# A change to a kernel

A Trainium2 kernel in raw Bass. Each change is traced through the code before it is run; then its result is given, and at the end why.

## The inputs

From the reference program:

~~~python
D_MODEL = 1024
BATCH = 1
SEQ = 256
DEPTH = 1
DEC_BATCH = 8
DEC_SEQ = 1
PAST_LEN = 2048
PAGE_SIZE = 128
N_META = 16
RET_HEADS = 4
RET_DK = 128
RET_DV = 256
RET_QK = RET_HEADS * RET_DK
RET_V = RET_HEADS * RET_DV
CHUNK = 128
LEAD_PAD = (-N_META) % CHUNK
ROPE_BASE = 10000.0
POOL_WINDOWS = (2, 4, 8, 16)
POOL_GROUPS = 4
POOL_GROUP_DIM = D_MODEL // 8
POOL_WIDTH = POOL_GROUPS * POOL_GROUP_DIM
POOL_BUF = max(POOL_WINDOWS) - 1
N_EXPERTS = 32
TOP_K = 4
D_FF = D_MODEL
SWIGLU_LIMIT = 7.0
SWIGLU_ALPHA = 1.702
MOE_BLOCK = 128
EPS = 1e-6
IN_WIDTHS = (RET_QK, RET_QK, RET_V, RET_V, POOL_WIDTH, D_MODEL, D_MODEL)
IN_TOTAL = sum(IN_WIDTHS)
IN_SPLITS = tuple(int(s) for s in np.cumsum(IN_WIDTHS)[:-1])
kernel_name = "gated_retention_pool_moe_step"
_drawn_inputs = setup_inputs
def setup_inputs(seed: int = 0) -> dict:
    key = jax.random.key(seed)
    ks = jax.random.split(key, 24)
    f32 = jnp.float32
    nrm = lambda k, shape, s: jax.random.normal(k, shape, f32) * s
    return {
        "x_prompt": nrm(ks[0], (BATCH, SEQ, D_MODEL), 1.0),
        "x_sample": nrm(ks[1], (DEC_BATCH, DEC_SEQ, D_MODEL), 1.0),
        "state_ret": nrm(ks[2], (DEPTH, DEC_BATCH, RET_HEADS, RET_DK, RET_DV), 0.5),
        "state_pool": nrm(ks[3], (DEPTH, DEC_BATCH, POOL_BUF, POOL_WIDTH), 1.0),
        "meta_tokens": nrm(ks[4], (N_META, D_MODEL), 1.0),
        "norm_mix": 1.0 + nrm(ks[5], (DEPTH, D_MODEL), 0.05),
        "w_in": nrm(ks[6], (DEPTH, D_MODEL, IN_TOTAL), D_MODEL ** -0.5),
        "ret_gn": 1.0 + nrm(ks[7], (DEPTH, RET_V), 0.05),
        "pool_w": nrm(ks[8], (DEPTH, POOL_GROUPS, POOL_GROUP_DIM, POOL_GROUP_DIM), POOL_GROUP_DIM ** -0.5),
        "pool_scale": 1.0 + nrm(ks[9], (DEPTH, POOL_WIDTH), 0.05),
        "w_ret_branch": nrm(ks[10], (DEPTH, RET_V, D_MODEL), RET_V ** -0.5),
        "w_pool_branch": nrm(ks[11], (DEPTH, POOL_WIDTH, D_MODEL), POOL_WIDTH ** -0.5),
        "w_out": nrm(ks[12], (DEPTH, D_MODEL, D_MODEL), D_MODEL ** -0.5),
        "norm_ffn": 1.0 + nrm(ks[13], (DEPTH, D_MODEL), 0.05),
        "w_router": nrm(ks[14], (DEPTH, D_MODEL, N_EXPERTS), D_MODEL ** -0.5),
        "b_router": nrm(ks[15], (DEPTH, N_EXPERTS), 0.01),
        "w_gate_up": nrm(ks[16], (DEPTH, N_EXPERTS, D_MODEL, 2 * D_FF), D_MODEL ** -0.5),
        "b_gate_up": nrm(ks[17], (DEPTH, N_EXPERTS, 2 * D_FF), 0.02),
        "w_down": nrm(ks[18], (DEPTH, N_EXPERTS, D_FF, D_MODEL), D_FF ** -0.5),
        "b_down": nrm(ks[19], (DEPTH, N_EXPERTS, D_MODEL), 0.02),
        "norm_final": 1.0 + nrm(ks[20], (D_MODEL,), 0.05),
    }
def setup_inputs(seed=0):
    import zlib
    import numpy as np
    out = dict(_drawn_inputs(seed))
    spreads = {}
    factors = {'b_gate_up': 5.648, 'b_down': 6.54}
    for name, (base, spread) in spreads.items():
        noise = np.random.default_rng([zlib.crc32(name.encode()), seed]).standard_normal(out[name].shape)
        drawn = base * np.exp(spread * noise) if base else spread * noise
        out[name] = __import__('jax').numpy.asarray(drawn.astype(out[name].dtype))
    for name, factor in factors.items():
        out[name] = (out[name] * factor).astype(out[name].dtype)
    return out
~~~

## The kernel

This version passes the check below. Parts that the changes do not touch are left out, as marked.

~~~python
from contextlib import ExitStack
import numpy as np
import concourse.bass as bass
from concourse import mybir
F32 = mybir.dt.float32
F32R = mybir.dt.float32r
I32 = mybir.dt.int32
U32 = mybir.dt.uint32
ALU = mybir.AluOpType
ACT = mybir.ActivationFunctionType
AX = mybir.AxisListType
P = 128
D = 1024
KD = D // P
NPR, NS, NM = 256, 8, 16
NT = NPR + NS
NA = NT + NM
H, DK, DV = 4, 128, 256
PG = 4
WINDOWS = (2, 4, 8, 16)
PBUF = 15
NE = 32
TOPK = 4
CAP = 64
NPASS = -(-NT // CAP)
NPAIR = NE // 2
ALPHA, LIMIT = 1.702, 7.0
EPS = 1e-6
PAST = 2048
FAR = 4096.0
SLOT = 2048
RING = 12
STAGE = 8
HALF = SLOT // 2
ORDER = ([(0, "gu", k) for k in range(8)] + [(1, "gu", k) for k in range(2)] + [(0, "dn", k) for k in range(4)]
         + [(1, "gu", k) for k in range(2, 8)] + [(1, "dn", k) for k in range(4)])
NCH = len(ORDER)
UNITS = [(*c, h) for c in ORDER for h in range(2)]
NU = len(UNITS)
def ends_banks(u):
    return UNITS[u][1:3] == ("gu", KD - 1) or UNITS[u][1:] == ("dn", 3, 1)
SCATTER_AFTER = (3, 5, 6, 8, 9, 11, 12, 14)
COUNTED = [u for u in range(NU) if not ends_banks(u)]
LEAD = 4
AT = {(j, part, k): u for u, (j, part, k, h) in enumerate(UNITS) if h == 0}
D0_END = AT[0, "dn", 3] + 2
SWIGLU_AT = (AT[1, "gu", 0] + 4, AT[1, "dn", 0] + 4)
V0, K0, Q0, P0, G0, GA0, GB0 = 0, 8, 12, 16, 20, 28, 36
PROJ = [*range(8, 16), *range(4, 8), *range(0, 4), *range(24, 28), *range(16, 24), *range(28, 36), *range(36, 44)]
N_IN = len(PROJ)
T_POOL, T_YB, T_YA, T_OUT, T_END = 44, 48, 56, 64, 72
AUX_BANKS = {}
AUX_AFTER = {n: [] for n in range(-1, T_END)}
def _aux(after, name, banks):
    AUX_BANKS[name] = banks
    AUX_AFTER[after].append(name)
# ... lines 57 to 74 left out
AUX = [a for n in range(-1, T_END) for a in AUX_AFTER[n]]
AUX_AT = {a: i for i, a in enumerate(AUX)}
def bank_owner(i):
    last = 0
    for j in range(i):
        if set(AUX_BANKS[AUX[j]]) & set(AUX_BANKS[AUX[i]]):
            last = j + 1
    return last
CHUNKS = ([("in", n) for n in range(0, N_IN, 2)] + [("pb", c) for c in range(2)]
          + [("ret", c) for c in range(4)] + [("out", c) for c in range(4)])
MIX_SLOTS = 4
C_PB = N_IN // 2
C_RET, C_OUT = C_PB + 2, C_PB + 6
def last_tile(i):
    kind, c = CHUNKS[i]
    return {"in": c + 1, "pb": T_YB + 4 * c + 3, "ret": T_YA + 2 * c + 1, "out": T_OUT + 2 * c + 1}[kind]
ROOT_AFTER = {21: 0, 23: 1, 35: 2}
CONST = {}
# ... lines 93 to 98 left out
N_CONST = _o + (-_o) % 4
def constants():
    c = np.zeros((P, N_CONST), np.float32)
    def put(name, v):
        o, w = CONST[name]
        c[:, o:o + w] = v
# ... lines 105 to 128 left out
def log_decay():
    return np.log1p(-np.exp2(np.float32(-5.0) - np.arange(H, dtype=np.float32))).astype(np.float32)
CHUNK_DEC = [float(np.exp(np.float32(P) * g)) for g in log_decay()]
STEP_DEC = [float(np.exp(g)) for g in log_decay()]
def build(nc, ins, outs):
# ... lines 134 to 136 left out
    with ExitStack() as ctx:
        def sem(name):
            return ctx.enter_context(nc.semaphore(name))
        mixer_only = ExitStack()
        def sb(name, n, dt=F32, where=ctx):
            return where.enter_context(nc.sbuf_tensor(name, [P, n], dt))
        def msb(name, n):
            return sb(name, n, F32, mixer_only)
# ... lines 145 to 147 left out
        def slot(s):
            return ring[:, s * SLOT:(s + 1) * SLOT]
        def raw_half(u):
            o = (u // 2) % RING * SLOT + u % 2 * HALF
            return ring[:, o:o + HALF]
        def lo_half(u):
            o = (u // 2) % RING * SLOT + u % 2 * HALF
            return ring_r[:, o:o + HALF]
        early = [4 * SLOT]
        def in_ring(n):
            o = early[0]
            early[0] += n
            assert early[0] <= 8 * SLOT
            return ring[:, o:o + n]
# ... lines 162 to 173 left out
        def const(name):
            o, w = CONST[name]
            return consts[:, o:o + w]
        ident, ones = const("ident"), const("ones")
        z_T = sb("z_T", KD * NT).rearrange("p (k t) -> p k t", k=KD)
        y_T = z_T
        normed = sb("normed", 3 * D).rearrange("p (t d) -> p t d", t=3)
        params = sb("params", 28 + 16 * NE)
        norm_mix, gn_w, pool_scale, norm_ffn = (params[:, a:b] for a, b in ((0, 8), (8, 16), (16, 20), (20, 28)))
        b_gu = params[:, 28:28 + 16 * NE].rearrange("p (e m) -> p e m", e=NE)
        small = sb("small", 128)
        stats = small[:, 0:24].rearrange("p (h s) -> p h s", h=H)
        moments = small[:, 24:32].rearrange("p (h s) -> p h s", h=H)
        spread = small[:, 32:36]
        sumsq, rms, rstd = small[:, 40:43], small[:, 44:47], small[:, 48:51]
        top = small[:, 56:80].rearrange("p (t j) -> p t j", t=3)
        neg_top = small[:, 80:83]
        gate_sum, gate_rec = small[:, 84:87], small[:, 88:91]
        most = small[0:1, 92:93]
# ... lines 193 to 198 left out
        logits, expd, chosen, gates, gates_s = (route[:, a] for a in range(5))
        place = sb("place", 3 * (NE + 2)).rearrange("p (t e) -> p t e", t=3)
        tok = msb("tok", 3 * D).rearrange("p (t d) -> p t d", t=3)
        u_T = msb("u_T", KD * NA).rearrange("p (k t) -> p k t", k=KD)
        qk = msb("qk", H * NT + H * NA)
        q_T = qk[:, 0:H * NT].rearrange("p (h t) -> p h t", h=H)
        k_T = qk[:, H * NT:].rearrange("p (h t) -> p h t", h=H)
        gate_a = qk[:, 0:KD * NT].rearrange("p (k t) -> p k t", k=KD)
        xn_T = gate_a
        vk = msb("vk", 3 * D + 3 * H * DK)
        v_tok = vk[:, 0:2 * D].rearrange("p (t v) -> p t v", t=2)
        k_tok = vk[:, 2 * D:2 * D + 2 * H * DK].rearrange("p (t d) -> p t d", t=2)
# ... lines 211 to 226 left out
        w_router = msb("w_router", KD * NE).rearrange("p (k e) -> p k e", k=KD)
        b_router = msb("b_router", NE)
        squares = qk[:, D:2 * D]
        z_sq = rs[:, 0:D]
        w_ffn = rs[:, D:2 * D]
# ... lines 232 to 241 left out
        g_T = sb("g_T", 2 * NT).rearrange("p (j t) -> p j t", j=2)
        out_sq = h_raw[:, 0:D]
        psum = ctx.enter_context(nc.psum_tensor("psum", [P, 8, 512], F32))
        def banks(a, n=1):
            return psum[:, a:a + n].rearrange("p b c -> p (b c)")
        consts_in, x_in, rows_in, hist_in, misc_in, final_in = (
            sem(n) for n in ("consts_in", "x_in", "rows_in", "hist_in", "misc_in", "final_in"))
        wmix_in = [sem(f"wmix_in{s}") for s in range(MIX_SLOTS)]
        state_in = [sem(f"state_in{s}") for s in range(4)]
# ... lines 251 to 253 left out
        cleared, x_scaled, sq_done, rms_done, rstd_done = (
            sem(n) for n in ("cleared", "x_scaled", "sq_done", "rms_done", "rstd_done"))
        params_turned, params_ready, x_turned, u_ready = (
            sem(n) for n in ("params_turned", "params_ready", "x_turned", "u_ready"))
        tile_done, act_took, dve_took = sem("tile_done"), sem("act_took"), sem("dve_took")
# ... lines 259 to 261 left out
        outer_read, o_s_ready, ret_out = sem("outer_read"), sem("o_s_ready"), sem("ret_out")
        spread_ready, spread_rooted = sem("spread_ready"), sem("spread_rooted")
        zeroed = sem("zeroed")
        mix_turned, h_ready, xn_ready, xn_turned, xn_T_ready = (
            sem(n) for n in ("mix_turned", "h_ready", "xn_ready", "xn_turned", "xn_T_ready"))
        logits_done, neg_ready, exp_ready, chosen_ready, placed, pairs_ready, place_ready = (
            sem(n) for n in ("logits_done", "neg_ready", "exp_ready", "chosen_ready", "placed", "pairs_ready",
                             "place_ready"))
# ... lines 270 to 276 left out
                             "act_ready"))
        down_done, out_ready, gates_turned, g_T_ready, scattered, y_added = (
            sem(n) for n in ("down_done", "out_ready", "gates_turned", "g_T_ready", "scattered", "y_added"))
        h_turned, h_T_ready, bias_in = sem("h_turned"), sem("h_T_ready"), sem("bias_in")
        ffn_in, ffn_scaled, b_gu_in, gates_ready = (sem(n) for n in ("ffn_in", "ffn_scaled", "b_gu_in", "gates_ready"))
        y_turned, y_taken, y_sq, y_rms, y_rstd, y_ready = (
            sem(n) for n in ("y_turned", "y_taken", "y_sq", "y_rms", "y_rstd", "y_ready"))
        class Steps:
            def __init__(self, eng, s):
                self.eng, self.s, self.n, self.base = eng, s, 0, 0
            def __call__(self, ins):
                self.n += 1
                ins.then_inc(self.s, 1)
                return ins
            def wait(self):
                self.eng.wait_ge(self.s, self.n + self.base)
        def wait_taken(eng, n):
            if n < T_YB:
                eng.wait_ge(act_took, n + 1)
            elif n < T_OUT:
                eng.wait_ge(dve_took, n - T_YB + 1)
            else:
                eng.wait_ge(act_took, T_YB + n - T_OUT + 1)
        TILES = ((0, P), (P, P), (2 * P, NS))
        gu_w = ins["w_gate_up"].rearrange("l e (k p) f -> (l e) p k f", p=P)
        dn_w = ins["w_down"].rearrange("l e (k p) f -> (l e) p k f", p=P)
        def wait_used(eng, it, u):
            if u < 0:
                it, u = it - 1, u + NU
            j, part, _, h = UNITS[u]
            if ends_banks(u) and part == "gu":
                eng.wait_ge(gu_done, 4 * (2 * it + j) + 2 * h + 2)
            elif ends_banks(u):
                eng.wait_ge(down_done, 2 * (2 * it + j) + 4)
            else:
                eng.wait_ge(half_used, len(COUNTED) * it + COUNTED.index(u) + 1 + STAGE)
        def load_chunk(sp, p, i):
            j, part, k = ORDER[i]
            e, s = 2 * p + j, i % RING
            if part == "gu":
                src = gu_w[bass.ds(e, 1), :, k, :].rearrange("a p f -> p (a f)")
                sp.dma_start(slot(s), src).then_inc(expert_in[s], 16)
            else:
                src = dn_w[bass.ds(e, 1), :, 2 * k:2 * k + 2, :].rearrange("a p k f -> p (a k) f")
                sp.dma_start(slot(s).rearrange("p (k f) -> p k f", k=2), src).then_inc(expert_in[s], 16)
# ... lines 322 to 366 left out
            def pair(it, p, first=0):
                for i in range(first, NCH):
                    wait_used(sp, it, 2 * (i - RING) + 1)
                    load_chunk(sp, p, i)
# ... lines 371 to 389 left out
        def _(pool):
# ... lines 391 to 404 left out
            def only_k(b):
                if b >= 2:
                    pool.wait_ge(aux_done, AUX_AT[("outer", b - 2)] + 1)
                nc.gpsimd.tensor_scalar(k_only[0:NS, b % 2].rearrange("p h d -> p (h d)"), k_sm[0:NS, :],
                                        ident[0:NS, b:b + 1], None, ALU.mult).then_inc(k_only_ready, 1)
            def decay_state(b):
                pool.wait_ge(state_in[b % 4], 16 * (b // 4 + 1))
                for h in range(H):
                    last = nc.gpsimd.tensor_scalar(state_s[:, b % 4, h], state_s[:, b % 4, h], STEP_DEC[h], None,
                                                   ALU.mult)
                last.then_inc(state_decayed, 1)
# ... lines 416 to 440 left out
            for b in range(NS):
# ... lines 442 to 446 left out
                if 1 <= b <= 4:
                    s = b - 1
                    pool.wait_ge(state_out[s], 16)
                    pool.wait_ge(outer_read, s + 1)
                    pool.dma_start(state_s[:, s], state_ret[0, s + 4].rearrange("h d v -> d h v")).then_inc(
                        state_in[s], 16)
                if 2 <= b <= 5:
                    decay_state(b + 2)
            pool.dma_start(ret_prompt[0, 0].rearrange("h d v -> d h v"), ret_s[:, 0]).then_inc(ret_out, 16)
            pool.dma_start(pool_prompt[0, 0], p_rows[0:PBUF, :]).then_inc(stored, 16)
            pool.dma_start(pool_sample[0, :, PBUF - 1, :], p_rows[32:32 + NS, :]).then_inc(stored, 16)
            nc.gpsimd.memset(route[:, :, :, :], 0.0).then_inc(zeroed, 1)
            nc.gpsimd.memset(top_f[:, :, :], float(NE)).then_inc(zeroed, 1)
            pool.wait_ge(h_T_ready, KD)
            pool.wait_ge(chosen_ready, 1)
            pool.wait_ge(ffn_scaled, 3)
            pool.dma_start(w_final[0:NE, :], ins["b_down"].rearrange("l e d -> (l e) d")).then_inc(bias_in, 16)
            nc.gpsimd.memset(g_T[:, :, :], 0.0).then_inc(half_used, STAGE)
            nc.gpsimd.memset(out_sb[:, 0, :], 0.0).then_inc(out_ready, 2)
            pool.wait_ge(down_done, 2)
            pool.dma_start(w_final[:, :], ins["norm_final"].rearrange("(a d) -> a d", a=1).broadcast_to([P, D])).then_inc(
                final_in, 16)
        @block.tensor
        def _(pe):
# ... lines 471 to 545 left out
            def read_state(b):
                if b == 0:
                    pe.wait_ge(params_ready, 2)
                pe.wait_ge(aux_took, AUX_AT[("outer", b)] + 1)
                for h in range(H):
                    for v in range(2):
                        m = 2 * h + v
                        last = mm(psum[:, 3, m * NS + b:m * NS + b + 1], state_s[:, b % 4, h, v * P:(v + 1) * P],
                                  q_s[:, h, b:b + 1], start=True, stop=True)
                last.then_inc(outer_read, 1)
# ... lines 556 to 572 left out
            for n in range(T_END):
# ... lines 574 to 595 left out
                else:
# ... lines 597 to 603 left out
                    if n == T_OUT:
                        pe.wait_ge(dve_took, T_OUT - T_YB)
                pe.wait_ge(wmix_in[i % MIX_SLOTS], 16 * (i // MIX_SLOTS + 1))
                for k in range(nk):
                    last = mm(o[:, 0:width], w[:, k, cols:cols + P], x[:, k, 0:width], start=k == 0, stop=k == nk - 1)
                last.then_inc(tile_done, 1)
                for a in AUX_AFTER[n]:
                    aux(a)
                if 25 <= n < 25 + NS:
                    read_state(n - 25)
            for t, (c0, n) in enumerate(TILES):
                bank = (4, 6, 3)[t]
                if t == 0:
                    wait_taken(pe, T_END - 1)
                for d in range(KD):
                    o = banks(bank, 2)[0:n, d * P:(d + 1) * P] if t < 2 else psum[0:n, 3 if d < 4 else 0,
                                                                                 (d % 4) * P:(d % 4 + 1) * P]
                    last = pe.transpose(o, u_T[:, d, c0:c0 + n], ident)
                last.then_inc(mix_turned, 1)
            for k in range(KD):
                if k == 0:
                    pe.wait_ge(xn_ready, 3)
                if k >= 2:
                    pe.wait_ge(xn_T_ready, k - 1)
                for t, (c0, n) in enumerate(TILES):
                    last = pe.transpose(psum[:, 1 + k % 2, c0:c0 + n], normed[0:n, t, k * P:(k + 1) * P],
                                        ident[0:n, 0:n])
                last.then_inc(xn_turned, 1)
            pe.wait_ge(xn_T_ready, KD)
            for t, (c0, n) in enumerate(TILES):
                for k in range(KD):
                    last = mm(psum[0:n, 4, t * NE:(t + 1) * NE], xn_T[:, k, c0:c0 + n], w_router[:, k],
                              start=k == 0, stop=k == KD - 1)
            last.then_inc(logits_done, 1)
            for k in range(KD):
                if k >= 2:
                    pe.wait_ge(h_T_ready, k - 1)
                for t, (c0, n) in enumerate(TILES):
                    last = pe.transpose(psum[:, 6 + k % 2, c0:c0 + n], tok[0:n, t, k * P:(k + 1) * P],
                                        ident[0:n, 0:n])
                last.then_inc(h_turned, 1)
            pe.wait_ge(chosen_ready, 1)
            before = const("before")
            for t, (_, n) in enumerate(TILES):
                for s in range(t):
                    mm(psum[0:n, 5, t * NE:(t + 1) * NE], ones[:, 0:n], chosen[:, s], start=s == 0, stop=False)
                mm(psum[0:n, 5, t * NE:(t + 1) * NE], before[0:n, 0:n], chosen[0:n, t], start=t == 0, stop=True)
            for t, (_, n) in enumerate(TILES):
                last = mm(psum[:, 5, 3 * NE:4 * NE], ones[0:n, :], chosen[0:n, t], start=t == 0, stop=t == 2)
            last.then_inc(placed, 1)
            pe.wait_ge(gates_ready, 1)
            for t, (c0, n) in enumerate(TILES):
                last = pe.transpose(psum[0:NE, 3, c0:c0 + n], gates[0:n, t], ident[0:n, 0:n])
            last.then_inc(gates_turned, 1)
            def scatter(it, d):
                if d == 0:
                    pe.wait_ge(out_ready, 4 * it + 4)
                    pe.wait_ge(g_T_ready, 2 * it + 2)
                if d >= 2:
                    pe.wait_ge(y_added, KD * it + d - 1)
                for j in range(2):
                    last = mm(psum[:, 6 + d % 2, 0:NT], out_sb[:, j, d * P:(d + 1) * P], g_T[:, j], start=j == 0,
                              stop=j == 1)
                last.then_inc(scattered, 1)
            def gather(it):
                pe.wait_ge(one_hot_ready, it + 1)
                for k in range(KD):
                    for t, (_, n) in enumerate(TILES):
                        last = mm(psum[:, k // 4, (k % 4) * P:(k % 4 + 1) * P], normed[0:n, t, k * P:(k + 1) * P],
                                  one_hot[0:n, t].rearrange("p j c -> p (j c)"), start=t == 0, stop=t == 2)
                last.then_inc(gathered, 1)
# ... lines 675 to 698 left out
            def turn_hidden(it, j):
                e = 2 * it + j
                if j == 0:
                    pe.wait_ge(y_added, KD * it + KD)
                for m in range(16):
                    if m % 4 == 0:
                        pe.wait_ge(raw_ready, 4 * e + 1 + m // 4)
                    last = mm(psum[:, 6 + m // 8, (m % 8) * CAP:(m % 8 + 1) * CAP], h_raw[:, m * P:(m + 1) * P],
                              const("twin"), start=True, stop=True)
                    if m % 8 == 7:
                        last.then_inc(hidden_turned, 1)
# ... lines 710 to 727 left out
            gather(0)
            pe.wait_ge(bias_in, 16)
            for n in range(2):
                mm(psum[:, 4 + n], ident[0:NE, :], w_final[0:NE, n * 512:(n + 1) * 512], start=True,
                   stop=True).then_inc(down_done, 1)
            pe.wait_ge(h_T_ready, KD)
            pairs = pe.value_load(pairs_i[0:1, 0:1], min_val=NPAIR, max_val=NPAIR * NPASS)
            with pe.Fori(0, NPASS) as r:
                with pe.If(pairs > r * NPAIR):
# ... lines 737 to 746 left out
        def _(act_e):
            step = Steps(act_e, act_step)
            A = nc.scalar.activation
# ... lines 750 to 763 left out
            for n in range(T_YB):
# ... lines 765 to 792 left out
                else:
                    g = n - T_POOL
                    last = A(pooled[:, g], ps[:, 0:NT], ACT.Copy, scale=pool_scale[:, g:g + 1])
                last.then_inc(act_took, 1)
                if n in ROOT_AFTER:
                    i = ROOT_AFTER[n]
                    rows_n = NS if i == 2 else P
                    act_e.wait_ge(spread_ready, i + 1)
                    A(spread[0:rows_n], moments[0:rows_n, :, 1], ACT.Sqrt, bias=const("eps")[0:rows_n]).then_inc(
                        spread_rooted, 1)
            for n in range(T_OUT, T_END):
                act_e.wait_ge(tile_done, n + 1)
                nc.scalar.copy(u_T[:, n - T_OUT, 0:NT], psum[:, n % 3, 0:NT]).then_inc(act_took, 1)
            act_e.wait_ge(ret_out, 16)
            for t, (_, n) in enumerate(TILES):
                act_e.wait_ge(h_ready, t + 1)
                A(z_sq[0:n], tok[0:n, t], ACT.Square, accum_out=sumsq[0:n, t:t + 1]).then_inc(sq_done, 1)
                act_e.wait_ge(sq_done, t + 1)
            for t, (_, n) in enumerate(TILES):
                A(rms[0:n, t:t + 1], sumsq[0:n, t:t + 1], ACT.Sqrt, bias=const("eps")[0:n], scale=1.0 / D).then_inc(
                    rms_done, 1)
            for k in range(KD):
                act_e.wait_ge(xn_turned, k + 1)
                A(xn_T[:, k], psum[:, 1 + k % 2, 0:NT], ACT.Copy, scale=norm_ffn[:, k:k + 1]).then_inc(xn_T_ready, 1)
            act_e.wait_ge(neg_ready, 1)
            act_e.wait_ge(zeroed, 2)
            for t, (_, n) in enumerate(TILES):
                A(expd[0:n, t], logits[0:n, t], ACT.Exp, bias=neg_top[0:n, t:t + 1]).then_inc(exp_ready, 1)
            for k in range(KD):
                act_e.wait_ge(h_turned, k + 1)
                nc.scalar.copy(y_T[:, k], psum[:, 6 + k % 2, 0:NT]).then_inc(h_T_ready, 1)
            act_e.wait_ge(gates_turned, 1)
            act_e.wait_ge(half_used, STAGE)
            A(sumsq[0:1, 0:1], sumsq[0:1, 0:1], ACT.Silu)
            nc.scalar.copy(g_T[0:NE, 1], psum[0:NE, 3, 0:NT]).then_inc(g_T_ready, 2)
            def split(it, *units):
                for u in units:
                    c = u // 2
                    if u % 2 == 0:
                        act_e.wait_ge(expert_in[c % RING], 16 * (2 * it + c // RING + 1))
                    wait_used(act_e, it, u - STAGE)
                    nc.scalar.copy(stage_hi[u % STAGE][:, :], raw_half(u)).then_inc(split_hi, 1)
            def take_hidden(it, j):
                e = 2 * it + j
                for n in range(4):
                    act_e.wait_ge(gu_done, 4 * e + n + 1)
                    nc.scalar.copy(h_raw[:, n * 512:(n + 1) * 512], psum[:, n]).then_inc(raw_ready, 1)
            def take_down(n, j):
                for b in range(2):
                    act_e.wait_ge(down_done, 2 * n + 3 + b)
                    nc.scalar.copy(out_sb[:, j, b * 512:(b + 1) * 512], psum[:, 4 + b]).then_inc(out_ready, 1)
            def take_tokens(it):
                act_e.wait_ge(gathered, it + 1)
                nc.scalar.copy(x_parts[:, :, :, 0].rearrange("p k j c -> p (k j) c"),
                               banks(0, 2).rearrange("p (k c) -> p k c", c=CAP)).then_inc(x_hi, 1)
            def silu(it, j):
                act_e.wait_ge(gate_clipped, 2 * it + j + 1)
                A(hs[:, :, :], hg[:, :, :], ACT.Silu, scale=ALPHA).then_inc(silu_ready, 1)
            def gate(it, p):
                act_e.wait_ge(one_hot_ready, it + 1)
                for t in range(3):
                    for j in range(2):
                        last = A(gated[:, t, j], one_hot[:, t, j].rearrange("p (s c) -> p s c", s=1).broadcast_to(
                            [P, 2, CAP]), ACT.Copy, scale=gates_s[:, t, bass.ds(2 * p + j, 1)])
                last.then_inc(gated_ready, 1)
# ... lines 858 to 894 left out
        def _(dve):
            V = nc.vector
            step = Steps(dve, dve_step)
            def aux(a):
                i = AUX_AT[a]
                dve.wait_ge(aux_done, i + 1)
                kind, bank = a[0], AUX_BANKS[a][0]
                ps = banks(bank)
                if kind == "v":
                    c = slice(a[1] * P, (a[1] + 1) * P)
                    V.tensor_copy(v_tok[:, :, c], ps[:, 0:2 * P].rearrange("p (t c) -> p t c", t=2))
                    V.tensor_copy(v_sm[0:NS, c], ps[0:NS, 2 * P:3 * P])
                    last = V.tensor_copy(v_sm[32:32 + NM, c], ps[0:NM, 3 * P:4 * P])
                elif kind == "k":
                    j = a[1]
                    c = slice(j * P, (j + 1) * P)
                    V.tensor_scalar(k_tok[:, :, c], ps[:, 0:2 * P].rearrange("p (t c) -> p t c", t=2),
                                    const("k_dec")[:, j:j + 1], None, ALU.mult)
                    V.tensor_copy(k_sm[0:NS, c], ps[0:NS, 2 * P:3 * P])
                    step(V.tensor_copy(k_sm[32:32 + NM, c], ps[0:NM, 3 * P:4 * P]))
                    step.wait()
                    last = V.tensor_scalar(k_sm[32:32 + NM, c], k_sm[32:32 + NM, c],
                                           const("k_dec_meta")[32:32 + NM, j:j + 1], None, ALU.mult)
                elif kind == "hist":
                    for g, w in enumerate(WINDOWS):
                        rows_g = ps[:, g * P:g * P + NS * PBUF].rearrange("p (b t) -> p b t", b=NS)
                        last = V.tensor_reduce(hist_sum[:, g], rows_g[:, :, PBUF - w + 1:], AX.X, ALU.add)
                elif kind == "s_meta":
                    last = V.tensor_copy(ret_s[:, 0].rearrange("p h v -> p (h v)"), banks(bank, 2))
                elif kind == "score":
                    c = a[1]
                    V.tensor_tensor(qd[:, c], q_T[:, :, c * P:(c + 1) * P],
                                    const("q_dec").rearrange("p (h i) -> p h i", h=H), ALU.mult)
                    last = V.tensor_tensor(scores[:, c].rearrange("p h i -> p (h i)"), ps, const("mask"), ALU.mult)
                elif kind == "s_next":
                    c = a[1]
                    for h in range(H):
                        last = V.scalar_tensor_tensor(ret_s[:, 1 - c, h], ret_s[:, c, h], CHUNK_DEC[h],
                                                      banks(bank, 2)[:, h * DV:(h + 1) * DV], ALU.mult, ALU.add)
                elif kind == "o":
                    group_norm(a[1], P, banks(bank, 2))
                    last = None
                elif kind == "ptok":
                    V.tensor_copy(p_rows[0:PBUF, :], ps[0:PBUF])
                    last = V.tensor_copy(p_rows[32:32 + NS, :], banks(bank + 1)[0:NS])
                elif kind == "outer":
                    b = a[1]
                    dve.wait_ge(state_decayed, b + 1)
                    s = state_s[:, b % 4].rearrange("p h v -> p (h v)")
                    last = V.tensor_tensor(s, s, banks(bank, 2), ALU.add)
                elif kind == "o_turn":
                    group_norm(2, NS, banks(bank, 2))
                    last = None
                elif kind == "z":
                    j = a[1]
                    dve.wait_ge(act_took, GA0)
                    last = V.scalar_tensor_tensor(z_T[:, j], ps[:, 0:NT], gn_w[:, j:j + 1], z_T[:, j], ALU.mult,
                                                  ALU.mult)
                if last is not None:
                    last.then_inc(aux_took, 1)
# ... lines 955 to 978 left out
            for n in range(T_OUT):
# ... lines 980 to 1000 left out
                elif T_YA <= n:
# ... lines 1002 to 1005 left out
                    step(V.tensor_tensor(gate_a[:, d], psum[:, n % 3, 0:NT], gate_a[:, d], ALU.mult))
                    step.wait()
                    V.tensor_tensor(gate_a[:, d], gate_a[:, d], gate_b[:, d], ALU.add).then_inc(dve_took, 1)
                for a in AUX_AFTER[n]:
                    aux(a)
                if n == 33:
                    dve.wait_ge(outer_read, NS)
                    V.tensor_copy(hs_T.rearrange("p m b -> p (m b)"), psum[:, 3, 0:8 * NS]).then_inc(o_s_ready, 1)
            for t, (_, n) in enumerate(TILES):
                dve.wait_ge(mix_turned, t + 1)
                if t < 2:
                    V.tensor_tensor(tok[0:n, t], banks((4, 6)[t], 2)[0:n], tok[0:n, t], ALU.add).then_inc(h_ready, 1)
                else:
                    step(V.tensor_tensor(tok[0:n, t, 0:512], psum[0:n, 3], tok[0:n, t, 0:512], ALU.add))
                    step.wait()
                    V.tensor_tensor(tok[0:n, t, 512:], psum[0:n, 0], tok[0:n, t, 512:], ALU.add).then_inc(h_ready, 1)
            dve.wait_ge(rms_done, 6)
            for t, (_, n) in enumerate(TILES):
                step(V.reciprocal(rstd[0:n, t:t + 1], rms[0:n, t:t + 1]))
            step.wait()
            for t, (_, n) in enumerate(TILES):
                V.tensor_scalar(normed[0:n, t], tok[0:n, t], rstd[0:n, t:t + 1], None, ALU.mult).then_inc(xn_ready, 1)
            dve.wait_ge(xn_turned, KD)
            dve.wait_ge(ffn_in, 16)
            dve.wait_ge(xn_ready, 3)
            for t, (_, n) in enumerate(TILES):
                V.tensor_tensor(normed[0:n, t], normed[0:n, t], w_ffn[0:n], ALU.mult).then_inc(ffn_scaled, 1)
            dve.wait_ge(logits_done, 1)
            dve.wait_ge(zeroed, 2)
            for t, (_, n) in enumerate(TILES):
                step(V.tensor_tensor(logits[0:n, t], psum[0:n, 4, t * NE:(t + 1) * NE], b_router[0:n, :], ALU.add))
            step.wait()
            for t, (_, n) in enumerate(TILES):
                step(V.max(top[0:n, t], logits[0:n, t]))
            step.wait()
            for t, (_, n) in enumerate(TILES):
                last = V.tensor_scalar(neg_top[0:n, t:t + 1], top[0:n, t, 0:1], -1.0, None, ALU.mult)
# ... lines 1043 to 1049 left out
            for t in range(3):
                step(V.tensor_tensor(match[:, 4 * t:4 * t + 4],
                                     const("experts").rearrange("p (a e) -> p a e", a=1).broadcast_to([P, TOPK, NE]),
                                     top_f[:, t, 0:TOPK].rearrange("p (j a) -> p j a", a=1).broadcast_to(
                                         [P, TOPK, NE]), ALU.is_equal))
            step.wait()
            for t in range(3):
                last = V.tensor_reduce(chosen[:, t], match[:, 4 * t:4 * t + 4].rearrange("p j e -> p e j"), AX.X,
                                       ALU.add)
                if t == 2:
                    last.then_inc(chosen_ready, 1)
            dve.wait_ge(exp_ready, 3)
            dve.wait_ge(chosen_ready, 1)
            step(V.tensor_tensor(gates[:, :, :], expd[:, :, :], chosen[:, :, :], ALU.mult))
            step.wait()
            step(V.tensor_reduce(gate_sum, gates[:, :, :], AX.X, ALU.add))
            step.wait()
            step(V.tensor_scalar(gate_sum, gate_sum, 1e-30, None, ALU.max))
            step.wait()
            step(V.reciprocal(gate_rec, gate_sum))
            step.wait()
            V.tensor_tensor(gates[:, :, :], gates[:, :, :],
                            gate_rec.rearrange("p (t a) -> p t a", a=1).broadcast_to([P, 3, NE]),
                            ALU.mult).then_inc(gates_ready, 1)
            dve.wait_ge(gates_ready, 1)
            step(V.tensor_scalar(gates_s[:, :, :], gates[:, :, :], 1.0 / ALPHA, None, ALU.mult))
            step(V.tensor_scalar(place[:, :, 0:NE], chosen[:, :, :], -FAR, FAR, ALU.mult, ALU.add))
            step.wait()
            dve.wait_ge(placed, 1)
            step(V.tensor_tensor(place[:, 0:2, 0:NE], place[:, 0:2, 0:NE],
                                 psum[:, 5, 0:2 * NE].rearrange("p (t e) -> p t e", t=2), ALU.add))
            step(V.tensor_tensor(place[0:NS, 2, 0:NE], place[0:NS, 2, 0:NE], psum[0:NS, 5, 2 * NE:3 * NE], ALU.add))
            step.wait()
            V.tensor_scalar(place[:, :, NE:NE + 2], place[:, :, 0:2], float(CAP), None, ALU.subtract).then_inc(
                place_ready, 1)
            step(V.tensor_reduce(most, psum[0:1, 5, 3 * NE:4 * NE], AX.X, ALU.max))
            step.wait()
            step(V.tensor_scalar(beyond, const("passes")[0:1], most, float(NPAIR), ALU.is_lt, ALU.mult))
            step.wait()
            step(V.tensor_reduce(pairs_f, beyond, AX.X, ALU.add))
            step.wait()
            V.tensor_copy(pairs_i[0:1, 0:1], pairs_f).then_inc(pairs_ready, 1)
            loop = Steps(dve, dve_loop)
            iota = const("iota").rearrange("p (t j c) -> p t j c", t=1, j=1).broadcast_to([P, 3, 2, CAP])
            def bias(e, m0):
                return b_gu[:, bass.ds(e, 1), m0:m0 + KD].rearrange("p a (m c) -> p (a m) c", c=1).broadcast_to(
                    [P, KD, CAP])
            def split(it, *units):
                for u in units:
                    dve.wait_ge(split_hi, NU * it + u + 1)
                    V.tensor_tensor(lo_half(u), raw_half(u), stage_hi[u % STAGE][:, :].bitcast(F32),
                                    ALU.subtract).then_inc(split_lo, 1)
            def choose(r, p2):
                dve.wait_ge(place_ready, r + 1)
                V.tensor_tensor(one_hot, iota, place[:, :, bass.ds(p2, 2)].rearrange(
                    "p t (j c) -> p t j c", c=1).broadcast_to([P, 3, 2, CAP]), ALU.is_equal).then_inc(one_hot_ready, 1)
            def take_tokens(it):
                dve.wait_ge(x_hi, it + 1)
                V.tensor_tensor(x_parts[:, :, :, 1].rearrange("p k j c -> p (k j) c"),
                                banks(0, 2).rearrange("p (k c) -> p k c", c=CAP),
                                x_parts[:, :, :, 0].bitcast(F32).rearrange("p k j c -> p (k j) c"),
                                ALU.subtract).then_inc(x_lo, 1)
            def add_scattered(it, tiles):
                for d in tiles:
                    dve.wait_ge(scattered, KD * it + d + 1)
                    V.tensor_tensor(y_T[:, d], y_T[:, d], psum[:, 6 + d % 2, 0:NT], ALU.add).then_inc(y_added, 1)
# ... lines 1116 to 1137 left out
            LOOP_STEPS = 6
# ... lines 1139 to 1177 left out
_INS = ["x_prompt", "x_sample", "state_ret", "state_pool", "meta_tokens", "norm_mix", "w_in", "ret_gn", "pool_w",
        "pool_scale", "w_ret_branch", "w_pool_branch", "w_out", "norm_ffn", "w_router", "b_router", "w_gate_up",
        "b_gate_up", "w_down", "b_down", "norm_final"]
_OUTS = [(1, NPR, D), (NS, 1, D), (1, 1, H, DK, DV), (1, 1, PBUF, PG * P), (1, NS, H, DK, DV), (1, NS, PBUF, PG * P)]
def kernel(**inputs):
    import numpy as _np
    import concourse.bacc as _bacc
    from concourse.bass_utils import run_bass_kernel_spmd as _run
    nc = _bacc.Bacc("TRN2", target_bir_lowering=False, num_devices=1)
    arrays = {f"in_{n}": _np.ascontiguousarray(inputs[n]) for n in _INS}
    arrays["in_consts"] = constants()
    ins = {n[3:]: nc.dram_tensor(n, a.shape, F32, kind="ExternalInput").ap() for n, a in arrays.items()}
    outs = [nc.dram_tensor(f"out_{i}", s, F32, kind="ExternalOutput").ap() for i, s in enumerate(_OUTS)]
    build(nc, ins, outs)
    r = _run(nc, [arrays], core_ids=[0])
    return tuple(r.results[0][f"out_{i}"] for i in range(len(_OUTS)))
~~~

## The check

Each version is built for the chip and then run in the instruction-level simulator with its race detector on. The run must end, and the outputs must be finite and agree with the reference within bounds. A version can fail by a data race, a semaphore race, a deadlock, NaN or inf, wrong values, a read of memory that it has not written, or a refusal by the build. The simulator fills memory that was never written with NaN and refuses most reads of bytes that still belong to an earlier tile.

## Change 1, to the kernel above

~~~diff
--- before.py
+++ after.py
@@ -185,7 +185,7 @@
         stats = small[:, 0:24].rearrange("p (h s) -> p h s", h=H)
         moments = small[:, 24:32].rearrange("p (h s) -> p h s", h=H)
         spread = small[:, 32:36]
-        sumsq, rms, rstd = small[:, 40:43], small[:, 44:47], small[:, 48:51]
+        sumsq, rms, rstd = small[:, 40:44], small[:, 44:47], small[:, 48:51]
         top = small[:, 56:80].rearrange("p (t j) -> p t j", t=3)
         neg_top = small[:, 80:83]
         gate_sum, gate_rec = small[:, 84:87], small[:, 88:91]
@@ -200,11 +200,11 @@
         place = sb("place", 3 * (NE + 2)).rearrange("p (t e) -> p t e", t=3)
         tok = msb("tok", 3 * D).rearrange("p (t d) -> p t d", t=3)
         u_T = msb("u_T", KD * NA).rearrange("p (k t) -> p k t", k=KD)
+        xn_T = u_T[:, :, 0:NT]
         qk = msb("qk", H * NT + H * NA)
         q_T = qk[:, 0:H * NT].rearrange("p (h t) -> p h t", h=H)
         k_T = qk[:, H * NT:].rearrange("p (h t) -> p h t", h=H)
         gate_a = qk[:, 0:KD * NT].rearrange("p (k t) -> p k t", k=KD)
-        xn_T = gate_a
         vk = msb("vk", 3 * D + 3 * H * DK)
         v_tok = vk[:, 0:2 * D].rearrange("p (t v) -> p t v", t=2)
         k_tok = vk[:, 2 * D:2 * D + 2 * H * DK].rearrange("p (t d) -> p t d", t=2)
@@ -244,6 +244,8 @@
         psum = ctx.enter_context(nc.psum_tensor("psum", [P, 8, 512], F32))
         def banks(a, n=1):
             return psum[:, a:a + n].rearrange("p b c -> p (b c)")
+        def h_tok(t):
+            return banks((4, 6)[t], 2)
         consts_in, x_in, rows_in, hist_in, misc_in, final_in = (
             sem(n) for n in ("consts_in", "x_in", "rows_in", "hist_in", "misc_in", "final_in"))
         wmix_in = [sem(f"wmix_in{s}") for s in range(MIX_SLOTS)]
@@ -262,8 +264,7 @@
         outer_read, o_s_ready, ret_out = sem("outer_read"), sem("o_s_ready"), sem("ret_out")
         spread_ready, spread_rooted = sem("spread_ready"), sem("spread_rooted")
         zeroed = sem("zeroed")
-        mix_turned, h_ready, xn_ready, xn_turned, xn_T_ready = (
-            sem(n) for n in ("mix_turned", "h_ready", "xn_ready", "xn_turned", "xn_T_ready"))
+        h_turned, xn_ready = sem("h_turned"), sem("xn_ready")
         logits_done, neg_ready, exp_ready, chosen_ready, placed, pairs_ready, place_ready = (
             sem(n) for n in ("logits_done", "neg_ready", "exp_ready", "chosen_ready", "placed", "pairs_ready",
                              "place_ready"))
@@ -277,8 +278,8 @@
                              "act_ready"))
         down_done, out_ready, gates_turned, g_T_ready, scattered, y_added = (
             sem(n) for n in ("down_done", "out_ready", "gates_turned", "g_T_ready", "scattered", "y_added"))
-        h_turned, h_T_ready, bias_in = sem("h_turned"), sem("h_T_ready"), sem("bias_in")
-        ffn_in, ffn_scaled, b_gu_in, gates_ready = (sem(n) for n in ("ffn_in", "ffn_scaled", "b_gu_in", "gates_ready"))
+        bias_in = sem("bias_in")
+        ffn_in, b_gu_in, gates_ready = (sem(n) for n in ("ffn_in", "b_gu_in", "gates_ready"))
         y_turned, y_taken, y_sq, y_rms, y_rstd, y_ready = (
             sem(n) for n in ("y_turned", "y_taken", "y_sq", "y_rms", "y_rstd", "y_ready"))
         class Steps:
@@ -297,6 +298,7 @@
                 eng.wait_ge(dve_took, n - T_YB + 1)
             else:
                 eng.wait_ge(act_took, T_YB + n - T_OUT + 1)
+                eng.wait_ge(dve_took, n - T_YB + 1)
         TILES = ((0, P), (P, P), (2 * P, NS))
         gu_w = ins["w_gate_up"].rearrange("l e (k p) f -> (l e) p k f", p=P)
         dn_w = ins["w_down"].rearrange("l e (k p) f -> (l e) p k f", p=P)
@@ -457,9 +459,8 @@
             pool.dma_start(pool_sample[0, :, PBUF - 1, :], p_rows[32:32 + NS, :]).then_inc(stored, 16)
             nc.gpsimd.memset(route[:, :, :, :], 0.0).then_inc(zeroed, 1)
             nc.gpsimd.memset(top_f[:, :, :], float(NE)).then_inc(zeroed, 1)
-            pool.wait_ge(h_T_ready, KD)
             pool.wait_ge(chosen_ready, 1)
-            pool.wait_ge(ffn_scaled, 3)
+            pool.wait_ge(xn_ready, 4)
             pool.dma_start(w_final[0:NE, :], ins["b_down"].rearrange("l e d -> (l e) d")).then_inc(bias_in, 16)
             nc.gpsimd.memset(g_T[:, :, :], 0.0).then_inc(half_used, STAGE)
             nc.gpsimd.memset(out_sb[:, 0, :], 0.0).then_inc(out_ready, 2)
@@ -606,6 +607,10 @@
                 pe.wait_ge(wmix_in[i % MIX_SLOTS], 16 * (i // MIX_SLOTS + 1))
                 for k in range(nk):
                     last = mm(o[:, 0:width], w[:, k, cols:cols + P], x[:, k, 0:width], start=k == 0, stop=k == nk - 1)
+                    if n >= T_OUT and k == 0:
+                        for t, (c0, m) in enumerate(TILES):
+                            mm(o[:, c0:c0 + m], tok[0:m, t, d * P:(d + 1) * P], ident[0:m, 0:m], start=False,
+                               stop=False)
                 last.then_inc(tile_done, 1)
                 for a in AUX_AFTER[n]:
                     aux(a)
@@ -618,42 +623,25 @@
                 for d in range(KD):
                     o = banks(bank, 2)[0:n, d * P:(d + 1) * P] if t < 2 else psum[0:n, 3 if d < 4 else 0,
                                                                                  (d % 4) * P:(d % 4 + 1) * P]
-                    last = pe.transpose(o, u_T[:, d, c0:c0 + n], ident)
-                last.then_inc(mix_turned, 1)
-            for k in range(KD):
-                if k == 0:
-                    pe.wait_ge(xn_ready, 3)
-                if k >= 2:
-                    pe.wait_ge(xn_T_ready, k - 1)
-                for t, (c0, n) in enumerate(TILES):
-                    last = pe.transpose(psum[:, 1 + k % 2, c0:c0 + n], normed[0:n, t, k * P:(k + 1) * P],
-                                        ident[0:n, 0:n])
-                last.then_inc(xn_turned, 1)
-            pe.wait_ge(xn_T_ready, KD)
+                    last = pe.transpose(o, y_T[:, d, c0:c0 + n], ident)
+                last.then_inc(h_turned, 1)
             for t, (c0, n) in enumerate(TILES):
                 for k in range(KD):
-                    last = mm(psum[0:n, 4, t * NE:(t + 1) * NE], xn_T[:, k, c0:c0 + n], w_router[:, k],
+                    last = mm(psum[0:n, 1, t * NE:(t + 1) * NE], xn_T[:, k, c0:c0 + n], w_router[:, k],
                               start=k == 0, stop=k == KD - 1)
             last.then_inc(logits_done, 1)
-            for k in range(KD):
-                if k >= 2:
-                    pe.wait_ge(h_T_ready, k - 1)
-                for t, (c0, n) in enumerate(TILES):
-                    last = pe.transpose(psum[:, 6 + k % 2, c0:c0 + n], tok[0:n, t, k * P:(k + 1) * P],
-                                        ident[0:n, 0:n])
-                last.then_inc(h_turned, 1)
             pe.wait_ge(chosen_ready, 1)
             before = const("before")
             for t, (_, n) in enumerate(TILES):
                 for s in range(t):
-                    mm(psum[0:n, 5, t * NE:(t + 1) * NE], ones[:, 0:n], chosen[:, s], start=s == 0, stop=False)
-                mm(psum[0:n, 5, t * NE:(t + 1) * NE], before[0:n, 0:n], chosen[0:n, t], start=t == 0, stop=True)
-            for t, (_, n) in enumerate(TILES):
-                last = mm(psum[:, 5, 3 * NE:4 * NE], ones[0:n, :], chosen[0:n, t], start=t == 0, stop=t == 2)
+                    mm(psum[0:n, 2, t * NE:(t + 1) * NE], ones[:, 0:n], chosen[:, s], start=s == 0, stop=False)
+                mm(psum[0:n, 2, t * NE:(t + 1) * NE], before[0:n, 0:n], chosen[0:n, t], start=t == 0, stop=True)
+            for t, (_, n) in enumerate(TILES):
+                last = mm(psum[:, 2, 3 * NE:4 * NE], ones[0:n, :], chosen[0:n, t], start=t == 0, stop=t == 2)
             last.then_inc(placed, 1)
             pe.wait_ge(gates_ready, 1)
             for t, (c0, n) in enumerate(TILES):
-                last = pe.transpose(psum[0:NE, 3, c0:c0 + n], gates[0:n, t], ident[0:n, 0:n])
+                last = pe.transpose(psum[0:NE, 2, P + c0:P + c0 + n], gates[0:n, t], ident[0:n, 0:n])
             last.then_inc(gates_turned, 1)
             def scatter(it, d):
                 if d == 0:
@@ -730,7 +718,7 @@
             for n in range(2):
                 mm(psum[:, 4 + n], ident[0:NE, :], w_final[0:NE, n * 512:(n + 1) * 512], start=True,
                    stop=True).then_inc(down_done, 1)
-            pe.wait_ge(h_T_ready, KD)
+            pe.wait_ge(g_T_ready, 2)
             pairs = pe.value_load(pairs_i[0:1, 0:1], min_val=NPAIR, max_val=NPAIR * NPASS)
             with pe.Fori(0, NPASS) as r:
                 with pe.If(pairs > r * NPAIR):
@@ -802,29 +790,29 @@
                         spread_rooted, 1)
             for n in range(T_OUT, T_END):
                 act_e.wait_ge(tile_done, n + 1)
-                nc.scalar.copy(u_T[:, n - T_OUT, 0:NT], psum[:, n % 3, 0:NT]).then_inc(act_took, 1)
+                nc.scalar.copy(y_T[:, n - T_OUT], psum[:, n % 3, 0:NT]).then_inc(act_took, 1)
             act_e.wait_ge(ret_out, 16)
             for t, (_, n) in enumerate(TILES):
-                act_e.wait_ge(h_ready, t + 1)
-                A(z_sq[0:n], tok[0:n, t], ACT.Square, accum_out=sumsq[0:n, t:t + 1]).then_inc(sq_done, 1)
-                act_e.wait_ge(sq_done, t + 1)
+                act_e.wait_ge(h_turned, t + 1)
+                if t < 2:
+                    A(z_sq[0:n], h_tok(t), ACT.Square, accum_out=sumsq[0:n, t:t + 1]).then_inc(sq_done, 1)
+                else:
+                    A(z_sq[0:n, 0:512], psum[0:n, 3], ACT.Square, accum_out=sumsq[0:n, 2:3]).then_inc(sq_done, 1)
+                    A(z_sq[0:n, 512:], psum[0:n, 0], ACT.Square, accum_out=sumsq[0:n, 3:4]).then_inc(sq_done, 1)
+            act_e.wait_ge(sq_done, 4)
+            A(sumsq[0:NS, 2:3], sumsq[0:NS, 2:3], ACT.Identity, bias=sumsq[0:NS, 3:4]).then_inc(sq_done, 1)
+            act_e.wait_ge(sq_done, 5)
             for t, (_, n) in enumerate(TILES):
                 A(rms[0:n, t:t + 1], sumsq[0:n, t:t + 1], ACT.Sqrt, bias=const("eps")[0:n], scale=1.0 / D).then_inc(
                     rms_done, 1)
-            for k in range(KD):
-                act_e.wait_ge(xn_turned, k + 1)
-                A(xn_T[:, k], psum[:, 1 + k % 2, 0:NT], ACT.Copy, scale=norm_ffn[:, k:k + 1]).then_inc(xn_T_ready, 1)
             act_e.wait_ge(neg_ready, 1)
             act_e.wait_ge(zeroed, 2)
             for t, (_, n) in enumerate(TILES):
                 A(expd[0:n, t], logits[0:n, t], ACT.Exp, bias=neg_top[0:n, t:t + 1]).then_inc(exp_ready, 1)
-            for k in range(KD):
-                act_e.wait_ge(h_turned, k + 1)
-                nc.scalar.copy(y_T[:, k], psum[:, 6 + k % 2, 0:NT]).then_inc(h_T_ready, 1)
             act_e.wait_ge(gates_turned, 1)
             act_e.wait_ge(half_used, STAGE)
             A(sumsq[0:1, 0:1], sumsq[0:1, 0:1], ACT.Silu)
-            nc.scalar.copy(g_T[0:NE, 1], psum[0:NE, 3, 0:NT]).then_inc(g_T_ready, 2)
+            nc.scalar.copy(g_T[0:NE, 1], psum[0:NE, 2, P:P + NT]).then_inc(g_T_ready, 2)
             def split(it, *units):
                 for u in units:
                     c = u // 2
@@ -1011,29 +999,19 @@
                 if n == 33:
                     dve.wait_ge(outer_read, NS)
                     V.tensor_copy(hs_T.rearrange("p m b -> p (m b)"), psum[:, 3, 0:8 * NS]).then_inc(o_s_ready, 1)
-            for t, (_, n) in enumerate(TILES):
-                dve.wait_ge(mix_turned, t + 1)
-                if t < 2:
-                    V.tensor_tensor(tok[0:n, t], banks((4, 6)[t], 2)[0:n], tok[0:n, t], ALU.add).then_inc(h_ready, 1)
-                else:
-                    step(V.tensor_tensor(tok[0:n, t, 0:512], psum[0:n, 3], tok[0:n, t, 0:512], ALU.add))
-                    step.wait()
-                    V.tensor_tensor(tok[0:n, t, 512:], psum[0:n, 0], tok[0:n, t, 512:], ALU.add).then_inc(h_ready, 1)
+            for n in range(T_OUT, T_END):
+                dve.wait_ge(tile_done, n + 1)
+                V.tensor_scalar(xn_T[:, n - T_OUT], psum[:, n % 3, 0:NT], norm_ffn[:, n - T_OUT:n - T_OUT + 1], None,
+                                ALU.mult).then_inc(dve_took, 1)
             dve.wait_ge(rms_done, 6)
             for t, (_, n) in enumerate(TILES):
                 step(V.reciprocal(rstd[0:n, t:t + 1], rms[0:n, t:t + 1]))
             step.wait()
-            for t, (_, n) in enumerate(TILES):
-                V.tensor_scalar(normed[0:n, t], tok[0:n, t], rstd[0:n, t:t + 1], None, ALU.mult).then_inc(xn_ready, 1)
-            dve.wait_ge(xn_turned, KD)
-            dve.wait_ge(ffn_in, 16)
-            dve.wait_ge(xn_ready, 3)
-            for t, (_, n) in enumerate(TILES):
-                V.tensor_tensor(normed[0:n, t], normed[0:n, t], w_ffn[0:n], ALU.mult).then_inc(ffn_scaled, 1)
             dve.wait_ge(logits_done, 1)
             dve.wait_ge(zeroed, 2)
             for t, (_, n) in enumerate(TILES):
-                step(V.tensor_tensor(logits[0:n, t], psum[0:n, 4, t * NE:(t + 1) * NE], b_router[0:n, :], ALU.add))
+                step(V.scalar_tensor_tensor(logits[0:n, t], psum[0:n, 1, t * NE:(t + 1) * NE], rstd[0:n, t:t + 1],
+                                            b_router[0:n, :], ALU.mult, ALU.add))
             step.wait()
             for t, (_, n) in enumerate(TILES):
                 step(V.max(top[0:n, t], logits[0:n, t]))
@@ -1058,6 +1036,12 @@
                                        ALU.add)
                 if t == 2:
                     last.then_inc(chosen_ready, 1)
+            dve.wait_ge(ffn_in, 16)
+            for t, (_, n) in enumerate(TILES):
+                parts = [(h_tok(t), slice(0, D))] if t < 2 else [(psum[:, 3], slice(0, 512)), (psum[:, 0], slice(512, D))]
+                for h, c in parts:
+                    V.scalar_tensor_tensor(normed[0:n, t, c], h[0:n], rstd[0:n, t:t + 1], w_ffn[0:n, c], ALU.mult,
+                                           ALU.mult).then_inc(xn_ready, 1)
             dve.wait_ge(exp_ready, 3)
             dve.wait_ge(chosen_ready, 1)
             step(V.tensor_tensor(gates[:, :, :], expd[:, :, :], chosen[:, :, :], ALU.mult))
@@ -1077,12 +1061,12 @@
             step.wait()
             dve.wait_ge(placed, 1)
             step(V.tensor_tensor(place[:, 0:2, 0:NE], place[:, 0:2, 0:NE],
-                                 psum[:, 5, 0:2 * NE].rearrange("p (t e) -> p t e", t=2), ALU.add))
-            step(V.tensor_tensor(place[0:NS, 2, 0:NE], place[0:NS, 2, 0:NE], psum[0:NS, 5, 2 * NE:3 * NE], ALU.add))
+                                 psum[:, 2, 0:2 * NE].rearrange("p (t e) -> p t e", t=2), ALU.add))
+            step(V.tensor_tensor(place[0:NS, 2, 0:NE], place[0:NS, 2, 0:NE], psum[0:NS, 2, 2 * NE:3 * NE], ALU.add))
             step.wait()
             V.tensor_scalar(place[:, :, NE:NE + 2], place[:, :, 0:2], float(CAP), None, ALU.subtract).then_inc(
                 place_ready, 1)
-            step(V.tensor_reduce(most, psum[0:1, 5, 3 * NE:4 * NE], AX.X, ALU.max))
+            step(V.tensor_reduce(most, psum[0:1, 2, 3 * NE:4 * NE], AX.X, ALU.max))
             step.wait()
             step(V.tensor_scalar(beyond, const("passes")[0:1], most, float(NPAIR), ALU.is_lt, ALU.mult))
             step.wait()
~~~

### Trace

1. The hunks, in the diff's order.
- `sumsq` widens to columns 40:44 of `small`.
- `xn_T` moves from `gate_a` to `u_T[:, :, 0:NT]`.
- `h_tok(t)` names banks 4-5 and 6-7.
- `mix_turned`, `h_ready`, `xn_turned`, `xn_T_ready`, `h_T_ready`, `ffn_scaled` go; `h_turned` is counted per token tile.
- `wait_taken` for n >= 64 waits on both engines.
- Pool waits for `xn_ready` 4 instead of `h_T_ready` and `ffn_scaled`.
- PE adds `tok` to output tiles by identity matmuls, transposes `y_T`, and drops two transpose loops. Logits go to bank 1, placement to bank 2 columns 0:128, turned gates to bank 2 columns 128:392. Its late wait becomes `g_T_ready` 2.
- ACT copies output tiles to `y_T` and squares h from PSUM.
- DVE scales output tiles into `xn_T`, folds `rstd` into the logits, builds `normed` from PSUM, and reads placement in bank 2.

2. Does `small` overlap? `sumsq` takes 40..43 and `rms` starts at 44. It does not.

3. Is the residual right? At k == 0 the main matmul has `start=True` over columns 0:width. The added ones have `start=False` at 0:128, 128:256, 256:264, with contraction 128, 128, 8. The written bits are set by the first matmul, so they add the transposed token rows; k = 1..7 continue the sum. `tok` was the residual operand before, with the same rows. The assignment of `d` and the shape `o` lie in lines left out. The printed arithmetic gives x + mix.

4. Do the new destinations destroy live data? `y_T` is `z_T`. ACT writes it after `tile_done` 65, when PE has finished tiles 56..63 and all before. `xn_T` lies in `u_T`, whose projection readers precede tile 64. The input of the output tiles appears to be `gate_a`, matching the wait on `dve_took` 16; it is no longer overwritten by `xn_T`. Both moves are consistent with the printed order.

5. Do the tile counts close? Tile 64 uses bank 1, tile 67 bank 1 again, tile 71 bank 2. For n = 64 `wait_taken` needs `act_took` 49 and `dve_took` 17; for n = 71 it needs 56 and 24. ACT supplies 48 + 8, DVE 16 + 8. Before the transposes PE waits for the last tile on both engines, so bank 0 may be reused. DVE's new loop waits only on PE, so no cycle appears.

6. May ACT and DVE take one tile together? For n = 64 ACT waits `tile_done` 65 and reads `psum[:, 1, 0:264]`. DVE waits the same value and reads the same bytes; no semaphore orders the two. The same holds at n = 67 and 71. The Trainium skill's PSUM page says reads by two different engines on one bank and quadrant collide, ScalarE against VectorE included, and can return wrong data. Read against read is not a byte hazard, so this counts as a bank conflict only. The suspicion stays open.

7. Do the squares finish before use? t = 0, 1 give `sq_done` 2, the two halves of t = 2 give 4. ACT waits 4, adds column 3 to column 2 by Identity with bias, reaches 5, waits 5, then takes roots. The count assumes no earlier increments of `sq_done`; those lines are left out. The dropped `wait_ge(sq_done, t + 1)` lets the t = 1 square overwrite the junk `z_sq` of t = 0 without a wait. Both are writes of strict-FIFO ScalarE and nothing reads them, so no wrong value follows.

8. Are logits and normed equal to before? Logits are (h * norm_ffn) @ w * rstd + b; the per-token scalar commutes with the product. `rstd` is ready by `step.wait()`. `normed` is h * rstd * w_ffn, with one PSUM tensor input and SBUF for the other, which is legal. For t = 2 parts use bank 3 for 0:512 and bank 0 for 512:1024, as PE wrote. Increments are 1 + 1 + 2 = 4, as Pool waits. ACT's squares ended before, through `rms_done` 6. `gather(0)` rewrites banks 0 and 1 only after `one_hot_ready` 1, which follows these reads in DVE's program.

9. Is bank 2 ordered? PE writes placement counts in columns 0:128 and increments `placed`. It then waits only `pe.wait_ge(gates_ready, 1)` and transposes into `psum[0:NE, 2, P + c0:P + c0 + n]`, columns 128:256, 256:384, 384:392, partitions 0:32. DVE increments `gates_ready` first, then runs `gates_s` and `place`, waits `placed`, and only then reads `psum[:, 2, 0:2 * NE]`, `psum[0:NS, 2, 64:96]` and `psum[0:1, 2, 96:128]`. So the release that lets PE write precedes all three DVE reads. No later wait by PE holds the transposes back.

10. Do the bytes overlap? Columns 0:128 and 128:392 are disjoint, so values are not overwritten. Bank and quadrant do coincide: bank 2, partitions 0:31. Before the change placement was in bank 5 and gates in bank 3, so the same missing order was harmless. The PSUM page says a TensorE write and a VectorE access to one bank and quadrant collide even at disjoint columns, and the guard must be by bank. ACT's later copy of `psum[0:NE, 2, P:P + NT]` waits `gates_turned` but likewise has no order against DVE's bank 2 reads.

11. Do the other replaced waits hold? Pool's `xn_ready` 4 comes after `chosen_ready`, hence after the logits were read. PE's `g_T_ready` 2 comes from ACT after `gates_turned` and `half_used` 8, both reachable: what Pool waits for before it raises `half_used` needs only PE work issued before this wait. `pairs_i` is written before `choose`, and `gather(0)` waits for that. No deadlock shows.

12. Weighing: arithmetic, counts and buffer lifetimes close. The bank conflicts do not: the paired ACT and DVE reads of every output tile, met first, and PE's write of turned gates into bank 2, with ACT's copy of them, against DVE's placement reads. All depend on the check treating a bank as the unit. The forecast is a PSUM bank conflict, with a pass possible if only overlapping bytes are compared.

Verdict before the run: it fails with a data race (chance of passing: 40 in 100).

### Result

The version failed with a data race.

~~~text
PsumBankConflict: PSUM bank conflict (core 0): Activation READ(psum) and the earlier DVE READ(psum) both use PSUM bank 1, partitions 0-31, and nothing orders them: the earlier instruction is DVE instruction #176 and engine Activation is only synchronized with DVE instructions through #175.
Prior Instruction I-3462 : DVE TensorScalarPtr wait:S[tile_done]>=65 out=[dt.float32@u_T_set:[[2240, 128], [1, 264]]] in=[dt.float32@psum_set+512:[[4096, 128], [1, 264]], dt.float32@params_set+20:[[540, 128], [1, 1]]] op0=AluOpType.mult reverse0=False op1=AluOpType.bypass reverse1=False apply_transpose=False is_tensor_scalar_addr=False is_scalar_tensor_tensor=False is_tensor_tensor_scan=False negate_second_output=False  update:S[dve_took]++1
Current Instruction I-2720 : ACT TensorCopy wait:S[tile_done]>=65 out=[dt.float32@z_T_set:[[2112, 128], [1, 264]]] in=[dt.float32@psum_set+512:[[4096, 128], [1, 264]]]  update:S[act_took]++1
~~~

## Trying a fix

Step 6 found this: ACT I-2720 and DVE I-3462 read tile 64 in bank 1 behind the same `tile_done` 65. DVE must wait for each tile's `act_took`. Steps 9 and 10 give the second slip; `pairs_ready` 1 puts PE behind every bank 2 placement read.

~~~diff
--- before.py
+++ after.py
@@ -640,5 +640,5 @@
                 last = mm(psum[:, 2, 3 * NE:4 * NE], ones[0:n, :], chosen[0:n, t], start=t == 0, stop=t == 2)
             last.then_inc(placed, 1)
-            pe.wait_ge(gates_ready, 1)
+            pe.wait_ge(pairs_ready, 1)
             for t, (c0, n) in enumerate(TILES):
                 last = pe.transpose(psum[0:NE, 2, P + c0:P + c0 + n], gates[0:n, t], ident[0:n, 0:n])
@@ -1002,4 +1002,5 @@
             for n in range(T_OUT, T_END):
                 dve.wait_ge(tile_done, n + 1)
+                dve.wait_ge(act_took, T_YB + n - T_OUT + 1)
                 V.tensor_scalar(xn_T[:, n - T_OUT], psum[:, n % 3, 0:NT], norm_ffn[:, n - T_OUT:n - T_OUT + 1], None,
                                 ALU.mult).then_inc(dve_took, 1)
~~~

ACT reads each output tile before DVE, with counts 49 to 56, and never waits for DVE there, so no cycle forms. DVE reaches `pairs_ready` through `placed`, before PE's new wait, and that count also covers `gates_ready`. Remaining risks are hidden faults: the `z_sq` rewrite without its old wait, the left-out base of `sq_done`, and buffer releases in lines left out. A pass is likelier than not. Chance of passing: 73 in 100.

The patched version failed with a data race.

~~~text
RaceCondition: Single-core race (core 0)
WRITE(rs) without proper synchronization with prior op WRITE(rs) which is Activation instruction #106, but this WRITE is only synchronized with Activation instructions through #105.
Prior Instruction I-2737 : ACT Activation wait:S[h_turned]>=1 out=[dt.float32@rs_set:[[2048, 128], [1, 1024]], dt.float32@small_set+40:[[128, 128], [1, 1]]] in=[dt.float32@psum_set+2048:[[4096, 128], [1, 1024]], 0, 1, 0] func=ActivationFunctionType.Square  update:S[sq_done]++1
Current Instruction I-2739 : ACT Activation wait:S[h_turned]>=2 out=[dt.float32@rs_set:[[2048, 128], [1, 1024]], dt.float32@small_set+41:[[128, 128], [1, 1]]] in=[dt.float32@psum_set+3072:[[4096, 128], [1, 1024]], 0, 1, 0] func=ActivationFunctionType.Square  update:S[sq_done]++1
~~~

### A second try, on top of the first

The first try's cause held: the bank 1 conflict is gone, and a fault it hid shows. The earlier write, I-2737 (Activation #106), is the t = 0 square, which puts 1024 columns of junk into `z_sq`, that is `rs[:, 0:D]`. I-2739 is the t = 1 square and rewrites the same bytes behind `h_turned` 2 alone; ACT is synchronized with itself only through #105. The change dropped `act_e.wait_ge(sq_done, t + 1)`, which step 7 took for harmless because ScalarE is FIFO; the check wants a completion wait even between two writes of one engine. The same hole lies between t = 1 and the two halves of t = 2. The repair is a wait after each whole-row square. The halves write disjoint columns and need none between them; `sq_done` 4 covers both.

~~~diff
--- before.py
+++ after.py
@@ -797,4 +797,5 @@
                 if t < 2:
                     A(z_sq[0:n], h_tok(t), ACT.Square, accum_out=sumsq[0:n, t:t + 1]).then_inc(sq_done, 1)
+                    act_e.wait_ge(sq_done, t + 1)
                 else:
                     A(z_sq[0:n, 0:512], psum[0:n, 3], ACT.Square, accum_out=sumsq[0:n, 2:3]).then_inc(sq_done, 1)
~~~

Waits for `sq_done` 1 and 2 put each rewrite of `z_sq` behind the completed square before it. ACT waits only for its own increments, so no deadlock arises. The counts assume `sq_done` starts here at 0, as the old loop's waits of 1 to 3 suggest. A further hidden race could lie in the moved buffers or in `normed`, but `one_hot_ready` and `xn_ready` appear to cover the latter. A pass is likely. Chance of passing: 80 in 100.

The patched version passed the check.

The run confirms the version passes; it was not run on a chip. The patch orders the two reads of every output tile, so ACT and DVE no longer read one tile at once. "DVE must wait" is too strong: ACT waiting for `dve_took` would also order them. The `z_sq` waits order junk writes that no printed line reads; by the printed lines they satisfy the check's race rule and change no value. The `pairs_ready` hunk delays PE's gate transposes and was not tested alone. That `sq_done` starts here at 0 was inferred from the old loop's waits; the lines that would show it are left out.

## Why change 1 failed

The deciding rule stands in the first message and in the Trainium skill's PSUM page: two engines may not access one bank and quadrant at once, two reads included. Before the change ACT was the only reader of an output tile in PSUM. DVE met the mix later, in the banks of the transposes, behind `mix_turned`.

The second fault has its own rule, borne out by the last two runs: the check asks for a completion wait between these ScalarE writes of the same bytes, although one engine issues both. The words "two writes of one engine" in the second try are too wide: PE's matmuls of one `k` loop write the same output without a wait between them, and pass. Before the change the wait for `sq_done` after each square supplied it.

A chip would be exposed to the first fault too. The PSUM page reports ScalarE reads overlapping VectorE reads on one bank and quadrant as `PSUM_COLLISION` on 20 of 20 executes, mostly with wrong data. Here one semaphore value releases both reads. No chip run of this kernel is shown.

The trace in hindsight. Step 6 decided the first failure. The result settles its open doubt that read against read counts.

Step 12 leaves "a pass possible if only overlapping bytes are compared". For the first pair, which reads the same 264 columns, that holds only because a byte check exempts read against read, as step 6 says. The check compares banks and counts two reads.

Step 7 found the missing wait between the squares and argued only from values: "no wrong value follows". No printed line reads `z_sq`, but the check has a race rule for writes as well, and the second run failed on it.

Steps 9 and 10 name a further fault, PE's turned gates in bank 2 against DVE's placement reads. It follows from the code, but no run reported it, since the first stopped earlier and both tries already carried the `pairs_ready` wait.

Step 4 rests on left-out lines for the output tiles' input.

To carry over. When a change gives a PSUM tile a second reader on another engine, check that a semaphore orders the two readers with each other, not only each behind the matmul. Apply it per bank and 32-partition quadrant, even for two reads. Before dropping a same-engine wait, check whether a later instruction reads or rewrites the same bytes, scratch output included.
